# A change to a kernel

A Trainium2 kernel in raw Bass. Each change is traced through the code before it is run; then its result is given, and at the end why.

## The inputs

From the reference program:

~~~python
D_MODEL = 2048
BATCH = 1
SEQ = 1024
DEPTH = 1
CHUNK = 64
N_MEM = 256
EPS = 1e-6
A_HEADS = 16
A_KV_HEADS = 2
A_HEAD_DIM = 64
WINDOW = 128
WINDOW_CHUNKS = WINDOW // CHUNK
A_WIDTH = A_HEADS * A_HEAD_DIM
B_HEADS = 4
B_HEAD_DIM = 128
B_WIDTH = B_HEADS * B_HEAD_DIM
IDX_HEADS = 4
IDX_DIM = 64
TOPK_MAX = 256
Q_BLOCK = 128
C_HEADS = 4
C_HEAD_DIM = 128
C_WIDTH = C_HEADS * C_HEAD_DIM
MIX_WIDTH = A_WIDTH + B_WIDTH + C_WIDTH
N_BUCKETS = 32
MAX_DISTANCE = 1024
N_BIAS_HEADS = A_HEADS + B_HEADS
SPLIT_SIZES = (A_WIDTH, A_KV_HEADS * A_HEAD_DIM, A_KV_HEADS * A_HEAD_DIM,
               B_WIDTH, B_WIDTH, B_WIDTH,
               IDX_HEADS * IDX_DIM, IDX_DIM, IDX_HEADS,
               C_WIDTH, MIX_WIDTH)
IN_WIDTH = sum(SPLIT_SIZES)
kernel_name = "hybrid_chunk_causal_swa_dsa_memory_block"
_drawn_inputs = setup_inputs
def setup_inputs(seed: int = 0) -> dict:
    key = jax.random.key(seed)
    ks = jax.random.split(key, 10)
    f32 = jnp.float32
    x = jax.random.normal(ks[0], (BATCH, SEQ, D_MODEL), f32)
    mem = jax.random.normal(ks[1], (BATCH, N_MEM, D_MODEL), f32)
    g_norm = 1.0 + 0.01 * jax.random.normal(ks[2], (DEPTH, D_MODEL), f32)
    w_in = jax.random.normal(ks[3], (DEPTH, D_MODEL, IN_WIDTH), f32) * D_MODEL ** -0.5
    sinks = jax.random.normal(ks[4], (DEPTH, A_HEADS), f32)
    rel_bias = 0.5 * jax.random.normal(ks[5], (N_BUCKETS, N_BIAS_HEADS), f32)
    g_mem = 1.0 + 0.01 * jax.random.normal(ks[6], (DEPTH, D_MODEL), f32)
    w_mem_kv = jax.random.normal(ks[7], (DEPTH, D_MODEL, 2 * C_WIDTH), f32) * D_MODEL ** -0.5
    w_out = jax.random.normal(ks[8], (DEPTH, MIX_WIDTH, D_MODEL), f32) * MIX_WIDTH ** -0.5
    g_final = 1.0 + 0.01 * jax.random.normal(ks[9], (D_MODEL,), f32)
    return {"x": x, "mem": mem, "g_norm": g_norm, "w_in": w_in, "sinks": sinks,
            "rel_bias": rel_bias, "g_mem": g_mem, "w_mem_kv": w_mem_kv,
            "w_out": w_out, "g_final": g_final}
def setup_inputs(seed=0):
    import zlib
    import numpy as np
    out = dict(_drawn_inputs(seed))
    spreads = {}
    factors = {'g_norm': 8.0, 'sinks': 8.0, 'g_mem': 8.0, 'g_final': 5.571}
    for name, (base, spread) in spreads.items():
        noise = np.random.default_rng([zlib.crc32(name.encode()), seed]).standard_normal(out[name].shape)
        drawn = base * np.exp(spread * noise) if base else spread * noise
        out[name] = __import__('jax').numpy.asarray(drawn.astype(out[name].dtype))
    for name, factor in factors.items():
        out[name] = (out[name] * factor).astype(out[name].dtype)
    return out
~~~

## The kernel

This version passes the check below. Parts that the changes do not touch are left out, as marked.

~~~python
import math
from contextlib import ExitStack
import concourse.bass as bass
from concourse import mybir
F32 = mybir.dt.float32
F32R = mybir.dt.float32r
BF16 = mybir.dt.bfloat16
ALU = mybir.AluOpType
ACT = mybir.ActivationFunctionType
AX = mybir.AxisListType
P = 128
SEQ, D = 1024, 2048
KT = D // P
NB = SEQ // P
NMEM = 256
EPS = 1e-6
CHUNK = 64
TOPK = 256
ROUNDS = TOPK // 8
NBUCKET, MAXDIST = 32, 1024
AH, BH, CH = 16, 4, 4
A_SCALE = 64 ** -0.5
BC_SCALE = 128 ** -0.5
MASKED = -3.0e38
TAKEN = -3.3e38
BELOW_MASKED = -3.2e38
C_AQ, C_AK, C_AV = 0, 1024, 1152
C_BQ, C_BK, C_BV = 1280, 1792, 2304
C_IQ, C_IK = 2816, 3072
C_CQ, C_GATE = 3140, 3652
IKW = 68
MEM_TILES = 8
T_AK, T_AV, T_IQ, T_IK, T_Q0 = 8, 9, 10, 12, 13
T_LOOP = 14
T_B = T_LOOP + 24
T_BHEAD = T_B + 2
T_ALL = T_BHEAD + 13
N_OUT = 4 * T_ALL
B_POS = [0, 3, 6, 10, 14, 18, 22, 26]
B_LAST = [0, 2, 4, 6, 9, 12, 15, 18]
def bucket_edges():
    half, exact = NBUCKET // 2, NBUCKET // 4
    def bucket(rel):
        n = abs(rel)
        if n < exact:
            b = n
        else:
            b = min(half - 1, exact + int(math.log(n / exact) / math.log(MAXDIST / exact) * (half - exact)))
        return b + (half if rel > 0 else 0)
    out, first = [], -(SEQ - 1)
# ... lines 51 to 55 left out
def mix_tile(m):
    return m + 12 if m < 4 else m - 4
class Semaphores:
    def __init__(self, sem):
# ... lines 60 to 68 left out
        self.ta_done = sem("ta_done")
        self.ident_zero = sem("ident_zero")
        self.ident_ready = sem("ident_ready")
        self.zeroed = sem("zeroed")
# ... lines 73 to 84 left out
        self.w_low = sem("w_low")
        self.w_used = sem("w_used")
        self.pg_free = sem("pg_free")
        self.pq_free = sem("pq_free")
        self.stage_ready = sem("stage_ready")
        self.v_turned = sem("v_turned")
        self.kz_copied = sem("kz_copied")
        self.kz_moved = sem("kz_moved")
        self.kz1_copied = sem("kz1_copied")
        self.kz1_moved = sem("kz1_moved")
        self.ikz_copied = sem("ikz_copied")
        self.ikz_moved = sem("ikz_moved")
        self.iwT_ready = sem("iwT_ready")
# ... lines 98 to 113 left out
        self.biasA_loaded = sem("biasA_loaded")
        self.sink_ready = sem("sink_ready")
        self.memkv_ready = sem("memkv_ready")
        self.logits_ready = sem("logits_ready")
        self.S_biased = sem("S_biased")
        self.S_max = sem("S_max")
# ... lines 120 to 126 left out
        self.ot_copied = sem("ot_copied")
        self.yf_ready = sem("yf_ready")
        self.y_high = sem("y_high")
        self.y_low = sem("y_low")
        self.y_free = sem("y_free")
# ... lines 132 to 146 left out
def hybrid_layer(nc, x, mem, g_norm, w_in, sinks, rel_bias, g_mem, w_mem_kv, w_out, g_final, out):
    ctx = ExitStack()
    with ctx:
        def dram(name, shape, dt=F32):
            return nc.dram_tensor(name, shape, dt, kind="Internal").ap()
        VA_LEN, VB_LEN = 384, 1152
        va_dram = dram("va_dram", (AH, VA_LEN))
        vb_dram = dram("vb_dram", (BH, VB_LEN))
        ta_dram = dram("ta_dram", (AH, P, 256))
# ... lines 156 to 162 left out
        def at(name, shape, dt, offset):
            return nc.alloc_sbuf_tensor_at(name, shape, dt, offset=offset)
        def take(nbytes):
            end[0] += nbytes
            return end[0] - nbytes
        KB = 1024
# ... lines 169 to 182 left out
        SA = at("SA", [P, 3, 2, 257], F32, R3)
        SB = at("SB", [P, 2, SEQ], F32, R3)
        acc = at("acc", [P, 2, SEQ], F32, R3)
        av_stage = at("av_stage", [P, SEQ], F32, R3)
        PT = at("PT", [P, SEQ], F32, R3 + 8 * KB)
        relu_s = at("relu_s", [P, 2, SEQ], F32, R3 + 8 * KB)
        W = at("W", [P, SEQ], F32, R3 + 12 * KB)
        iwT = at("iwT", [P, SEQ], F32, R3 + 12 * KB)
        bv_stage = at("bv_stage", [P, SEQ], F32, R3 + 12 * KB)
        oT = at("oT", [P, SEQ], F32, R3 + 16 * KB)
        yf = at("yf", [P, SEQ], F32, R3 + 20 * KB)
        iq = at("iq", [P, 2, SEQ], F32, R3 + 16 * KB)
        yhi_s = at("yhi_s", [P, SEQ], F32R, R3 + 24 * KB)
# ... lines 196 to 200 left out
        q0 = at("q0", [P, SEQ], F32, R4)
        kz = at("kz", [P, 2, SEQ], F32, R4 + 4 * KB)
# ... lines 203 to 205 left out
        ak = at("ak", [P, SEQ], F32, R4 + 12 * KB)
        biasB = at("biasB", [P, SEQ], F32, R4 + 12 * KB)
        x_res = at("x_res", [P, 4, 512], F32, R4)
        R5 = take(16 * KB)
        VA = at("VA", [AH, VA_LEN], F32, R5)
        VB = at("VB", [BH, VB_LEN], F32, R5 + 2 * KB)
        mk = at("mk", [P, CH, NMEM], F32, R5)
        bk0 = at("bk0", [P, SEQ], F32, R5)
        mv = at("mv", [P, 2, CH, P], F32, R5 + 4 * KB)
        bv0 = at("bv0", [P, NB, P], F32, R5 + 4 * KB)
        gx_b = at("gx_b", [P, D], F32, R5 + 8 * KB)
        av = at("av", [P, NB, P], F32, R5 + 8 * KB)
        bv1 = at("bv1", [P, NB, P], F32, R5 + 8 * KB)
        sg = at("sg", [P, SEQ], F32, R5 + 12 * KB)
        gf_b = at("gf_b", [P, D], F32, R5)
        R6 = take(6 * KB)
        biasA = at("biasA", [P, 2, 256], F32, R6)
        maskB = at("maskB", [P, 2, SEQ], BF16, R6)
        mask_s = at("mask_s", [P, SEQ], BF16, R6 + 4 * KB)
        mv_stage = at("mv_stage", [P, NMEM], F32, R6)
        mk_now = at("mk_now", [P, NMEM], F32, R6)
        mv_now = at("mv_now", [P, 2, P], F32, R6 + KB)
        sq_junk = at("sq_junk", [P, D], BF16, R6)
# ... lines 229 to 248 left out
        def pb(name):
            return ctx.enter_context(nc.psum_tensor(name, [P, 2, 512], F32))
        PG, PQ, L, TO = pb("PG"), pb("PQ"), pb("L"), pb("TO")
        PROJ = (PG, PQ)
        T, O = TO[:, 0, :], TO[:, 1, :]
        bank = [t[:, i, :] for t in (PG, PQ, L, TO) for i in range(2)]
        def wide(t):
            return t[:, :, :].rearrange("p a b -> p (a b)")
        s = Semaphores(lambda n: ctx.enter_context(nc.semaphore(n)))
        w_loaded = [ctx.enter_context(nc.semaphore(f"w_loaded{i}")) for i in range(4)]
        x_loaded = [ctx.enter_context(nc.semaphore(f"x_loaded{i}")) for i in range(2)]
        xres_loaded = [ctx.enter_context(nc.semaphore(f"xres_loaded{i}")) for i in range(4)]
        y_loaded = [ctx.enter_context(nc.semaphore(f"y_loaded{i}")) for i in range(15)]
# ... lines 262 to 270 left out
        def _(sp):
            def chunk(n, c, src, k=4, width=P, first=False):
                if not first:
                    sp.wait_ge(s.w_low, n - 3)
                dst = w_raw[:, c, 0:512].rearrange("p (k n) -> p k n", k=k)[:, :, 0:width]
                sp.dma_start(dst, src).then_inc(w_loaded[c], 16)
            def tile(t, view, col, width=P, first=False):
                for c in range(4):
                    chunk(4 * t + c, c, view[c, :, :, bass.ds(col, width)], width=width, first=first)
# ... lines 280 to 294 left out
            skew = bass.AP(va_dram.tensor, va_dram.offset + P - 1, [[VA_LEN, AH], [-1, P], [1, 256]])
            sp.dma_start(ta_dram, skew).then_inc(s.ta_built, 16)
            sp.wait_ge(s.vb_stored, 16)
            skew = bass.AP(vb_dram.tensor, vb_dram.offset + P - 1, [[VB_LEN, BH], [-1, P], [1, SEQ]])
# ... lines 299 to 306 left out
            ta_w = ta_dram.rearrange("h p k -> p h k")
            sp.dma_start(ta_w[0:CHUNK, :, 192:256], neg_src).then_inc(s.ta_done, 16)
            sp.dma_start(ta_w[CHUNK:P, :, 0:CHUNK], neg_src).then_inc(s.ta_done, 16)
            with sp.Fori(1, MEM_TILES) as t:
                tile(t, w_mem_v, t * P)
# ... lines 312 to 316 left out
            tile(T_Q0, w_in_v, C_CQ)
            with sp.Fori(0, 3) as i:
                tile(T_LOOP + 2 * i, w_in_v, C_GATE + 12 * P + i * P)
                tile(T_LOOP + 1 + 2 * i, w_in_v, C_CQ + P + i * P)
            tile(T_LOOP + 6, w_in_v, C_GATE + 15 * P)
            tile(T_LOOP + 7, w_in_v, C_AQ)
            with sp.Fori(0, 7) as i:
                tile(T_LOOP + 8 + 2 * i, w_in_v, C_GATE + i * P)
                tile(T_LOOP + 9 + 2 * i, w_in_v, C_AQ + P + i * P)
            tile(T_LOOP + 22, w_in_v, C_GATE + 7 * P)
            tile(T_LOOP + 23, w_in_v, C_BQ)
            tile(T_B, w_in_v, C_BK)
            tile(T_B + 1, w_in_v, C_BV)
            with sp.Fori(0, 3) as h:
                tile(T_BHEAD + 4 * h, w_in_v, C_GATE + 8 * P + h * P)
                tile(T_BHEAD + 4 * h + 1, w_in_v, C_BQ + P + h * P)
                tile(T_BHEAD + 4 * h + 2, w_in_v, C_BK + P + h * P)
                tile(T_BHEAD + 4 * h + 3, w_in_v, C_BV + P + h * P)
            tile(T_BHEAD + 12, w_in_v, C_GATE + 11 * P)
            def load_y(half, m):
                cols = slice(512 * half, 512 * half + 512)
                sp.dma_start(y_hi[:, m, cols].bitcast(F32), yhi_dram[m, :, cols].bitcast(F32)).then_inc(y_loaded[m], 16)
                sp.dma_start(y_lo[:, m, cols].bitcast(F32), ylo_dram[m, :, cols].bitcast(F32)).then_inc(y_loaded[m], 16)
            def load_residual(q, col, half):
                for j in range(4):
                    if not (isinstance(q, int) and q == 0):
                        sp.wait_ge(s.out_free, 8 + 4 * (q - 1) + j + 1)
                    sp.dma_start(x_res[:, j, :], x_v[4 * half + j, :, bass.ds(col, 512)]).then_inc(xres_loaded[j], 16)
            def out_chunk(q, m, col):
                chunk(N_OUT + 16 * q + m, m % 4, w_out_v[mix_tile(m), :, bass.ds(col, 512)], k=1, width=512)
            for m in range(16):
                out_chunk(0, m, 0)
                if m == 0:
                    sp.wait_ge(s.y_free, 32 * 16)
                if m < 15:
                    if m % 4 == 0:
                        sp.wait_ge(s.w_used, 4 * T_ALL - 4 + m // 4 + 1)
                    load_y(0, m)
            sp.wait_ge(s.logits_ready, 8 * 16)
            sp.wait_ge(s.sg_ready, 1)
            load_residual(0, 0, 0)
            def out_loads(q, col, half, y_from=15):
                for m in range(16):
                    if m == 8:
                        load_residual(q, col, half)
                    out_chunk(q, m, col)
                    if m % 2 == 0 and y_from + m // 2 < 15:
                        load_y(1, y_from + m // 2)
# ... lines 365 to 372 left out
        def _(pool):
            pool.memset(ident[:, :], 0.0).then_inc(s.ident_zero, 1)
            pool.wait_ge(s.ident_zero, 1)
            pool.affine_select(out=ident[:, :], in_=ident[:, :], compare_op=ALU.not_equal, fill=1.0, base=0,
                               pattern=[[-1, P]], channel_multiplier=1).then_inc(s.ident_ready, 1)
            def low(n, c):
                pool.wait_ge(s.w_high, n + 1)
                pool.tensor_tensor(w_lo[:, c, :], w_raw[:, c, :], w_hi[:, c, :].bitcast(F32), ALU.subtract)\
                    .then_inc(s.w_low, 1)
# ... lines 382 to 386 left out
            def normalise(g, b, kind):
                pool.wait_ge(s.recip_ready, g + 1)
                if kind == "A":
                    k0 = P if b == 0 else 0
                    for e in range(2):
                        v = SA[:, b % 3, e, k0:256]
                        last = pool.tensor_tensor(v, v, rec[:, b, e:e + 1].to_broadcast([P, 256 - k0]), ALU.mult)
                else:
                    w = NMEM if kind == "C" else P * (b + 1)
                    v = SA[:, b % 3, 0, 0:w] if kind == "C" else SB[:, b % 2, 0:w]
                    last = pool.tensor_tensor(v, v, rec[:, b, 0:1].to_broadcast([P, w]), ALU.mult)
                last.then_inc(s.norm_ready, 1)
            def gated(m, pg_count):
                pool.wait_ge(s.ot_copied, 8 * m + 8)
                pool.wait_ge(s.pg_free, pg_count)
                pool.tensor_tensor(yf[:, :], oT[:, :], sg[:, :], ALU.mult).then_inc(s.yf_ready, 1)
            def y_low(m):
                pool.wait_ge(s.y_high, m + 1)
                pool.tensor_tensor(ylo_s[:, :], yf[:, :], yhi_s[:, :].bitcast(F32), ALU.subtract)\
                    .then_inc(s.y_low, 1)
            def mix(m, kind):
                for slot in range(16):
                    if slot % 2 == 0:
                        low(4 * T_LOOP + 8 * m + slot // 2 + 3, (slot // 2 + 3) % 4)
                    if 1 <= slot <= 8:
                        normalise(8 * m + slot - 1, slot - 1, kind)
                    if slot == 13:
                        gated(m, m + 8)
                    if slot == 15:
                        y_low(m)
# ... lines 417 to 420 left out
            for n in range(4 * T_B, 4 * T_BHEAD):
                low(n + 3, (n + 3) % 4)
            def head(h, pos, last=False):
                m = 12 + h
                for slot in range(24 if last else 32):
# ... lines 426 to 439 left out
            def y_last(half):
                cols = slice(512 * half, 512 * half + 512)
                pool.wait_ge(s.ot_copied, 8 * 15 + 4 + 4 * half)
                pool.wait_ge(s.sg_ready, 1)
                pool.tensor_tensor(yf[:, cols], oT[:, cols], sg[:, cols], ALU.mult).then_inc(s.yf_ready, 1)
                pool.wait_ge(s.y_high, 16 + half)
                pool.tensor_tensor(y_lo[:, 15, cols], yf[:, cols], y_hi[:, 15, cols].bitcast(F32), ALU.subtract)\
                    .then_inc(s.y_low, 1)
# ... lines 448 to 456 left out
        def store_scores(act, b):
            act.wait_ge(s.isc_done, b - 1)
            w = isc_width[b - 2]
            act.dma_start(isc_dram[b - 2, :, 0:w], acc[:, b % 2, 0:w]).then_inc(isc_stored[b % 2], 16)
        @block.scalar
        def _(act):
            def norm_root(j, e, raw):
                act.activation(sq_junk[:, :], raw, ACT.Square, accum_out=ssq[:, e:e + 1]).then_inc(s.sq_done, 1)
                act.wait_ge(s.ms_done, j + 1)
                act.activation(rms[:, e:e + 1], ms[:, e:e + 1], ACT.Sqrt).then_inc(s.rt_done, 1)
            def norm_high(j, e, dst, col):
                for kg in range(4):
                    act.wait_ge(s.turned, 4 * j + kg + 1)
                    act.activation(dst[:, 4 * kg:4 * kg + 4, bass.ds(col, P)],
                                   bank[4 * e + kg].rearrange("p (k t) -> p k t", k=4), ACT.Copy).then_inc(s.tr_hi, 1)
# ... lines 472 to 490 left out
            def high(t, c, first=False):
                act.wait_ge(w_loaded[c], 16 * t + 16)
                if not first:
                    act.wait_ge(s.w_used, 4 * t + c - 3)
                act.activation(w_hi[:, c, :], w_raw[:, c, :], ACT.Copy).then_inc(s.w_high, 1)
            def highs_ahead(t, c):
                if c == 0:
                    high(t, 3)
                else:
                    high(t + 1, c - 1)
            for c in range(3):
                high(0, c, first=True)
            def tile_highs(t):
                for c in range(4):
                    if isinstance(t, int) and t == 0 and c == 0:
                        high(0, 3, first=True)
                    else:
                        highs_ahead(t, c)
# ... lines 509 to 524 left out
            def values(t, stage, dst, count):
                p = PROJ[t % 2]
                act.wait_ge(s.w_used, 4 * t + 4)
                act.activation(stage[:, :], wide(p), ACT.Copy).then_inc(s.stage_ready, 1)
                act.wait_ge(s.v_turned, count)
                act.activation(dst[:, :, :].rearrange("p k d -> p (k d)"), wide(p), ACT.Copy)\
                   .then_inc(proj_free[t % 2], 1)
# ... lines 532 to 548 left out
            act.wait_ge(s.ikz_copied, 1)
            act.dma_start(ikz[CHUNK:P, 1, :], ikz[0:CHUNK, 0, :]).then_inc(s.ikz_moved, 16)
            act.wait_ge(s.iw_turned, 1)
            for slot in range(8):
# ... lines 553 to 565 left out
            act.wait_ge(s.w_used, 4 * T_Q0 + 4)
            act.activation(q0[:, :], wide(PQ), ACT.Copy).then_inc(s.pq_free, 1)
            act.wait_ge(s.isc_st0, 48)
            act.wait_ge(s.isc_st1, 48)
            def gate_exp(m, t):
                act.wait_ge(s.w_used, 4 * t + 4)
                act.activation(sg[:, :], wide(PG), ACT.Exp, scale=-1.0).then_inc(s.gate_exp, 1)
            def probs(g, b, kind):
                act.wait_ge(s.neg_ready, g + 1)
# ... lines 575 to 588 left out
            def turned_probs(g, b, kind):
                act.wait_ge(s.pt_ready, g + 1)
                a, z = (0, 256) if kind == "C" else (256 if b == 0 else 0, 512)
                act.activation(PT[:, a:z], T[:, a:z], ACT.Copy).then_inc(s.pt_copied, 1)
            def head_out(g, b):
                act.wait_ge(s.ot_ready, g + 1)
                act.activation(oT[:, P * b:P * b + P], O[:, 0:P], ACT.Copy).then_inc(s.ot_copied, 1)
            def y_high(m):
                act.wait_ge(s.yf_ready, m + 1)
                act.wait_ge(s.y_free, 32 * m + 32)
                act.activation(yhi_s[:, :], yf[:, :], ACT.Copy).then_inc(s.y_high, 1)
            def y_row(dst, m):
                return dst[bass.ds(m, 1), :, :].rearrange("o p t -> (o p) t").bitcast(F32)
            def y_store(m):
                act.wait_ge(s.y_low, m + 1)
                act.dma_start(y_row(yhi_dram, m), yhi_s[:, :].bitcast(F32)).then_inc(s.y_free, 16)
                act.dma_start(y_row(ylo_dram, m), ylo_s[:, :].bitcast(F32)).then_inc(s.y_free, 16)
            def mix(m, kind, pair=None, width=0):
                for slot in range(17):
                    if slot == 0 and kind == "A":
                        act.wait_ge(s.ta_done, 32)
                        act.wait_ge(s.S_max, 8 * m)
                        act.dma_start(biasA[:, :, :], ta_dram[bass.ds(2 * (m - 4), 2), :, :]
                                      .rearrange("h p k -> p h k")).then_inc(s.biasA_loaded, 16)
                    if slot == 0 and kind == "C":
                        act.activation(mk_now[:, :], mk[:, bass.ds(m, 1), :].rearrange("p o n -> p (o n)"), ACT.Copy)
                        act.activation(mv_now[:, :, :], mv[:, :, bass.ds(m, 1), :].rearrange("p k o d -> p k (o d)"),
                                       ACT.Copy).then_inc(s.memkv_ready, 1)
                    if 4 <= slot <= 11:
                        turned_probs(8 * m + slot - 4, slot - 4, kind)
                    if 5 <= slot <= 12:
                        head_out(8 * m + slot - 5, slot - 5)
                    if 1 <= slot <= 8:
                        probs(8 * m + slot - 1, slot - 1, kind)
                    if slot == 1 and pair is not None:
                        act.wait_ge(s.mask_done, pair + 1)
                        act.dma_start(mask_dram[pair, :, 0:width], mask_s[:, 0:width]).then_inc(s.mask_stored, 16)
                        act.dma_start(W[:, 0:width], isc_dram[pair, :, 0:width]).then_inc(s.W_loaded, 16)
                    if slot % 2 == 0 and slot < 16:
                        c = slot // 2
                        highs_ahead(T_LOOP + 2 * m + c // 4, c % 4)
                    if slot == 8:
                        gate_exp(m, T_LOOP + 2 * m)
                act.wait_ge(s.w_used, 4 * (T_LOOP + 2 * m + 2))
                act.activation(q0[:, :], wide(PQ), ACT.Copy).then_inc(s.pq_free, 1)
                y_high(m)
                y_store(m)
            for kind, lo, width in (("C", 0, 512), ("A", 2, 768), ("A", 4, 1024)):
                if lo == 4:
                    act.activation(kz[CHUNK:P, 1, :], ak[CHUNK:P, :], ACT.Copy).then_inc(s.kz1_copied, 1)
                    act.dma_start(kz[0:CHUNK, 0, :], ak[CHUNK:P, :]).then_inc(s.kz_moved, 16)
                if lo == 0:
                    act.wait_ge(s.kz_moved, 16)
                with act.Fori(lo, lo + 2) as pair:
                    mix(2 * pair, kind, pair, width)
                    mix(2 * pair + 1, kind)
            act.wait_ge(s.mask_done, 7)
            act.dma_start(mask_dram[6, :, :], mask_s[:, :]).then_inc(s.mask_stored, 16)
            tile_highs(T_B)
            act.wait_ge(s.w_used, 4 * T_B + 4)
            act.activation(bk0[:, :], wide(PG), ACT.Copy).then_inc(s.pg_free, 1)
            tile_highs(T_B + 1)
            def stage_values(t):
                act.wait_ge(s.w_used, 4 * t + 4)
                act.activation(bv_stage[:, :], wide(PQ), ACT.Copy).then_inc(s.stage_ready, 1)
            stage_values(T_B + 1)
            act.wait_ge(s.mask_stored, 16 * 7)
            def head(h, pos):
                m = 12 + h
                last = h == BH - 1
                def load_mask(b):
                    src = mask_dram[max(0, b - 1), :, P:3 * P] if b == 1 else mask_dram[max(0, b - 1), :, 0:P * (b + 1)]
                    act.dma_start(maskB[:, b % 2, 0:P * (b + 1)], src).then_inc((s.mask_ld0, s.mask_ld1)[b % 2], 16)
                act.wait_ge(s.S_max, 8 * m)
                if h == 0:
                    act.wait_ge(s.tb_built, 16)
                act.dma_start(biasB[:, :], tb_dram[h]).then_inc(s.biasB_loaded, 16)
                load_mask(0)
                load_mask(1)
                for slot in range(25 if last else 33):
                    if slot == 2:
                        act.wait_ge(s.v_turned, 6 + h)
                        act.activation((bv0, bv1)[h % 2][:, :, :].rearrange("p k d -> p (k d)"), wide(PQ), ACT.Copy)\
                           .then_inc(s.pq_free, 1)
                    for b in range(NB):
                        two = b >= 4
                        if slot == pos[b] + 4:
                            act.wait_ge(s.bpt_ready, 12 * h + (2 * b - 4 if two else b) + 1)
                            n = P * min(4, b + 1)
                            act.activation(PT[:, 0:n], T[:, 0:n], ACT.Copy).then_inc(s.bpt_copied, 1)
                        if slot == pos[b] + 5 and two:
                            act.wait_ge(s.bpt_ready, 12 * h + 2 * b - 4 + 2)
                            n = P * (b - 3)
                            act.activation(PT[:, 512:512 + n], T[:, 0:n], ACT.Copy).then_inc(s.bpt_copied, 1)
                        if slot == pos[b] + 6:
                            head_out(8 * m + b, b)
# ... lines 685 to 688 left out
                    if last and slot == 8:
                        gate_exp(m, T_BHEAD + 4 * h)
                        act.activation(gate_last[:, :], wide(PG), ACT.Copy).then_inc(s.pg_free, 1)
                    if slot % 2 == 0 and slot < (8 if last else 32):
                        c = slot // 2
# ... lines 694 to 701 left out
                    if slot == 16 and not last:
                        act.wait_ge(s.w_used, 4 * (T_BHEAD + 4 * h + 2))
                        act.activation((q0, q1)[(h + 1) % 2][:, :], wide(PQ), ACT.Copy).then_inc(s.pq_free, 1)
                    if slot == 24 and not last:
                        act.wait_ge(s.w_used, 4 * (T_BHEAD + 4 * h + 3))
                        act.activation((bk0, bk1)[(h + 1) % 2][:, :], wide(PG), ACT.Copy).then_inc(s.pg_free, 1)
                if last:
                    y_last(1)
                else:
                    stage_values(T_BHEAD + 4 * h + 3)
                    y_high(m)
                    y_store(m)
            def y_last(half):
                act.wait_ge(s.yf_ready, 16 + half)
                cols = slice(512 * half, 512 * half + 512)
                act.activation(y_hi[:, 15, cols], yf[:, cols], ACT.Copy).then_inc(s.y_high, 1)
            for h in range(BH - 1):
                head(h, B_POS)
            head(BH - 1, B_LAST)
            def roots(half):
                act.wait_ge(s.fin_ms, half + 1)
                act.activation(rms[:, 0:4], ms[:, 0:4], ACT.Sqrt).then_inc(s.fin_rt, 1)
            def store_out(half):
                for j in range(4):
                    act.wait_ge(s.fin_done, 4 * half + j + 1)
                    act.dma_start(out_v[4 * half + j], h_res[:, j, :]).then_inc(s.out_stored, 16)
            def squares(q, n):
                for j in range(4):
                    act.wait_ge(s.out_free, 8 + 4 * q + j + 1)
                    act.activation(sq_junk[:, 512 * j:512 * j + 512], h_res[:, j, bass.ds(n * 512, 512)], ACT.Square,
                                   accum_out=ssq[:, bass.ds(4 * j + n, 1)]).then_inc(s.sq_out, 1)
            def out_n(q, n, first=False, last=False):
                for k in range(3, 16 if last else 19):
                    high(T_ALL + 4 * q + k // 4, k % 4)
                    if k == 7:
                        squares(q - 1, 3 if first else n - 1)
                    if k == 8 and first:
                        roots(0)
                    if k == 12 and first:
                        store_out(0)
# ... lines 742 to 752 left out
        def _(dve):
            def carry():
                dve.memset(pace[:, :], 0.0)
# ... lines 756 to 774 left out
            def normed(j, e, raw, g):
                dve.wait_ge(s.sq_done, j + 1)
                dve.tensor_scalar(ms[:, e:e + 1], ssq[:, e:e + 1], 1.0 / D, EPS, ALU.mult, ALU.add)\
                   .then_inc(s.ms_done, 1)
                dve.wait_ge(s.rt_done, j + 1)
                dve.reciprocal(rstd[:, e:e + 1], rms[:, e:e + 1]).then_inc(s.rstd_done, 1)
                refine(slice(e, e + 1), 4 * j)
                dve.scalar_tensor_tensor(out=raw, in0=raw, scalar=rstd[:, e:e + 1], in1=g, op0=ALU.mult,
                                         op1=ALU.mult).then_inc(s.normed, 1)
            def refine(cols, done):
                dve.wait_ge(s.rstd_done, done + 1)
                dve.tensor_tensor(rfix[:, cols], rstd[:, cols], rstd[:, cols], ALU.mult).then_inc(s.rstd_done, 1)
                dve.wait_ge(s.rstd_done, done + 2)
                carry()
                dve.scalar_tensor_tensor(out=rfix[:, cols], in0=rfix[:, cols], scalar=-0.5, in1=ms[:, cols],
                                         op0=ALU.mult, op1=ALU.mult).then_inc(s.rstd_done, 1)
                dve.wait_ge(s.rstd_done, done + 3)
                carry()
                dve.scalar_tensor_tensor(out=rstd[:, cols], in0=rfix[:, cols], scalar=1.5, in1=rstd[:, cols],
                                         op0=ALU.add, op1=ALU.mult).then_inc(s.rstd_done, 1)
                dve.wait_ge(s.rstd_done, done + 4)
            def norm_low(j, e, hi, lo, col):
                for kg in range(4):
                    dve.wait_ge(s.tr_hi, 4 * j + kg + 1)
                    dve.tensor_tensor(lo[:, 4 * kg:4 * kg + 4, bass.ds(col, P)],
                                      bank[4 * e + kg].rearrange("p (k t) -> p k t", k=4),
                                      hi[:, 4 * kg:4 * kg + 4, bass.ds(col, P)].bitcast(F32), ALU.subtract)\
                       .then_inc(s.tr_lo, 1)
# ... lines 803 to 866 left out
            ROUNDS_AT = [[max(0, slot - 2) for slot in range(17)]]
# ... lines 868 to 871 left out
            def negated(g, b, n, scale):
                dve.wait_ge(s.S_max, g + 1)
                dve.tensor_scalar(neg[:, b, 0:n], mx[:, b, 0:n], -scale, None, ALU.mult).then_inc(s.neg_ready, 1)
            def maxima(m, b, kind):
                g = 8 * m + b
                dve.wait_ge(s.logits_ready, g + 1)
                if kind == "C":
                    dve.tensor_reduce(mx[:, b, 0:1], L[:, b % 2, 0:NMEM], AX.X, ALU.max).then_inc(s.S_max, 1)
                    negated(g, b, 1, BC_SCALE)
                else:
                    k0 = P if b == 0 else 0
                    if b == 0:
                        dve.wait_ge(s.biasA_loaded, 16 * (m - 3))
                    dve.tensor_copy(SA[:, b % 3, :, 256:257].rearrange("p e o -> p (e o)"), sink_now[:, :])
                    for e in range(2):
                        last = dve.tensor_tensor_reduce(SA[:, b % 3, e, k0:256], L[:, b % 2, 256 * e + k0:256 * e + 256],
                                                        biasA[:, e, k0:256], 1.0, sink_now[:, e:e + 1], ALU.add,
                                                        ALU.max, mx[:, b, e:e + 1])
                    last.then_inc(s.S_max, 1)
                    negated(g, b, 2, A_SCALE)
            def reciprocals(g, b, n):
                dve.wait_ge(s.probs_ready, g + 1)
                dve.reciprocal(rec[:, b, 0:n], den[:, b, 0:n]).then_inc(s.recip_ready, 1)
            def silu(m, part, gate=wide(PG), done=s.pg_free):
                if part == 0:
                    dve.wait_ge(s.gate_exp, m + 1)
                    dve.tensor_scalar(sg[:, :], sg[:, :], 1.0, None, ALU.add).then_inc(s.gate_step, 1)
                elif part < 3:
                    if part == 1:
                        dve.wait_ge(s.gate_step, 3 * m + 1)
                    v = sg[:, 512 * part - 512:512 * part]
                    dve.reciprocal(v, v).then_inc(s.gate_step, 1)
                else:
                    dve.wait_ge(s.gate_step, 3 * m + 3)
                    dve.tensor_tensor(sg[:, :], gate, sg[:, :], ALU.mult).then_inc(done, 1)
            def mix(m, kind, pair, second, width):
                if kind == "A":
                    dve.wait_ge(s.S_max, 8 * m)
                    dve.tensor_copy(sink_now[:, :], sinks8[:, bass.ds(2 * (m - 4), 2)]).then_inc(s.sink_ready, 1)
                    dve.wait_ge(s.sink_ready, m - 2)
                for slot in range(16):
                    if slot < 8:
                        maxima(m, slot, kind)
                    for n in range(ROUNDS_AT[second][slot], ROUNDS_AT[second][slot + 1]):
                        choose(pair, n, width)
                    if 1 <= slot <= 8:
                        reciprocals(8 * m + slot - 1, slot - 1, 2 if kind == "A" else 1)
                    if 9 <= slot <= 12:
                        silu(m, slot - 9)
            for kind, lo, width in (("C", 0, 512), ("A", 2, 768), ("A", 4, 1024)):
                if lo == 2:
                    dve.wait_ge(s.sink_ready, 1)
                with dve.Fori(lo, lo + 2) as pair:
                    mix(2 * pair, kind, pair, False, width)
                    mix(2 * pair + 1, kind, pair, True, width)
            def head(h, pos):
                m = 12 + h
                for slot in range(32):
                    if slot in pos:
# ... lines 931 to 940 left out
                        dve.tensor_tensor_reduce(SB[:, b % 2, 0:w], SB[:, b % 2, 0:w], maskB[:, b % 2, 0:w], 1.0,
                                                 MASKED, ALU.add, ALU.max, mx[:, b, 0:1]).then_inc(s.S_max, 1)
                        negated(g, b, 1, BC_SCALE)
                    if slot - 1 in pos:
# ... lines 945 to 984 left out
        def _(pe):
            def turn(u, b, srcs, inc):
                for i, src in enumerate(srcs):
                    last = pe.transpose(b[:, P * i:P * i + P], src, ident[:, :])
                last.then_inc(inc, 1)
            def norm_turn(j, e, raw, first=False):
                pe.wait_ge(s.normed, j + 1)
                for kg in range(4):
                    if not first:
                        pe.wait_ge(s.tr_lo, 4 * j + kg - 7)
                    turn(0, bank[4 * e + kg], [raw[:, P * (4 * kg + i):P * (4 * kg + i) + P] for i in range(4)], s.turned)
# ... lines 996 to 1002 left out
            def three(dst, hi, lo, rhs_hi, rhs_lo, start, stop):
                for d, r in zip(dst, rhs_hi):
                    pe.matmul(d, hi, r, start=start, stop=False)
                for d, r in zip(dst, rhs_lo):
                    pe.matmul(d, hi, r, start=False, stop=False)
                for d, r in zip(dst, rhs_hi):
                    last = pe.matmul(d, lo, r, start=False, stop=stop)
                return last
            def begin(t, e, half_t):
                if not (isinstance(t, int) and t < 2):
                    pe.wait_ge(proj_free[e], half_t)
            def mem_tile(t, e, half_t):
                begin(t, e, half_t)
                for c in range(4):
                    pe.wait_ge(s.w_low, 4 * t + c + 1)
                    for i in range(4):
                        k = 4 * c + i
                        last = three([PROJ[e][:, 0, 0:NMEM]], w_hi[:, c, P * i:P * i + P], w_lo[:, c, P * i:P * i + P],
                                     [memT_hi[:, k, :]], [memT_lo[:, k, :]], k == 0, k == 15)
                    last.then_inc(s.w_used, 1)
# ... lines 1023 to 1036 left out
            def turn_values(e, stage, count, n=NB):
                pe.wait_ge(s.stage_ready, count)
                p = wide(PROJ[e])
                for i in range(n):
                    last = pe.transpose(p[:, P * i:P * i + P], stage[:, P * i:P * i + P], ident[:, :])
                last.then_inc(s.v_turned, 1)
# ... lines 1043 to 1059 left out
            for j in range(8):
                slot_of(T_Q0, 1, T_Q0 // 2, j)
                if j == 0:
                    pe.wait_ge(s.ikz_copied, 1)
                    pe.wait_ge(s.ikz_moved, 16)
                    pe.wait_ge(s.zeroed, 2)
                for u in range(3 * j, 3 * j + 3):
                    b, h = 2 + u // 4, u % 4
# ... lines 1068 to 1071 left out
                    dst = wide(L if u % 2 == 0 else TO)
                    for a in range(0, P * (b + 1), 512):
                        z = min(a + 512, P * (b + 1))
                        last = pe.matmul(dst[:, a:z], iq[:, h // 2, P * b:P * b + P], ikz[:, h % 2, a:z],
                                         start=True, stop=True)
                    last.then_inc(s.idx_ready, 1)
            def logits(m, b, kind):
                if kind == "C":
                    if b == 0:
                        pe.wait_ge(s.pq_free, m + 7)
                        pe.wait_ge(s.memkv_ready, m + 1)
                    if b >= 2:
                        pe.wait_ge(s.probs_ready, 8 * m + b - 1)
                    last = pe.matmul(L[:, b % 2, 0:NMEM], q0[:, P * b:P * b + P], mk_now[:, :], start=True, stop=True)
                else:
                    if b == 0:
                        pe.wait_ge(s.pq_free, m + 7)
                    if b >= 2:
                        pe.wait_ge(s.S_max, 8 * m + b - 1)
                    k0 = P if b == 0 else 0
                    a = P * (b - 1) + k0
                    dst = L[:, b % 2, :].rearrange("p (e k) -> p e k", e=2)[:, :, k0:256]
                    last = pe.matmul(dst, q0[:, P * b:P * b + P], kz[:, :, a:P * (b + 1)], start=True, stop=True)
                last.then_inc(s.logits_ready, 1)
            def turn_probs(m, b, kind):
                pe.wait_ge(s.norm_ready, 8 * m + b + 1)
                for kt in range(1 if kind == "A" and b == 0 else 0, 2):
                    for e in range(2 if kind == "A" else 1):
                        i = 2 * kt + e if kind == "A" else kt
                        last = pe.transpose(T[:, P * i:P * i + P], SA[:, b % 3, e, P * kt:P * kt + P], ident[:, :])
                last.then_inc(s.pt_ready, 1)
            def weigh(m, b, kind, group):
                pe.wait_ge(s.pt_copied, 8 * m + b + 1)
                if b >= 1:
# ... lines 1106 to 1118 left out
            def mix(m, kind, group):
                for slot in range(16):
                    t = T_LOOP + 2 * m + slot // 8
                    slot_of(t, slot // 8, m + 7, slot % 8)
                    if 4 <= slot <= 11:
                        weigh(m, slot - 4, kind, group)
                    if 3 <= slot <= 10:
                        turn_probs(m, slot - 3, kind)
                    if slot <= 7:
                        logits(m, slot, kind)
            with pe.Fori(0, 4) as m:
                mix(m, "C", 0)
            pe.wait_ge(s.kz_moved, 16)
            pe.wait_ge(s.zeroed, 1)
            with pe.Fori(4, 8) as m:
                mix(m, "A", 0)
            pe.wait_ge(s.kz1_copied, 1)
            pe.wait_ge(s.kz_moved, 32)
            with pe.Fori(8, 12) as m:
                mix(m, "A", 1)
            for t in (T_B, T_B + 1):
                for j in range(8):
                    slot_of(t, t % 2, t // 2, j)
            def out_step(q, e, half, k):
# ... lines 1143 to 1207 left out
            def out_tile(q, e, half):
                pe.wait_ge(s.out_free, 4 * q + 4)
                for k in range(16):
                    out_step(q, e, half, k)
# ... lines 1212 to 1219 left out
_INS = ["x", "mem", "g_norm", "w_in", "sinks", "rel_bias", "g_mem", "w_mem_kv", "w_out", "g_final"]
_OUTS = [((1, SEQ, D), "float32")]
def kernel(**inputs):
# ... lines 1223 to 1228 left out
    for name in _INS:
        a = _np.ascontiguousarray(inputs[name])
        arrays[f"in_{name}_dram"] = a
        args.append(nc.dram_tensor(f"in_{name}_dram", a.shape, _mybir.dt.from_np(a.dtype), kind="ExternalInput").ap())
    for i, (shape, dtype) in enumerate(_OUTS):
        dt = _mybir.dt.from_np(_np.dtype(dtype))
        args.append(nc.dram_tensor(f"out_{i}_dram", shape, dt, kind="ExternalOutput").ap())
# ... lines 1236 to 1240 left out
~~~

## The check

Each version is built for the chip and then run in the instruction-level simulator with its race detector on. The run must end, and the outputs must be finite and agree with the reference within bounds. A version can fail by a data race, a semaphore race, a deadlock, NaN or inf, wrong values, a read of memory that it has not written, or a refusal by the build. The simulator fills memory that was never written with NaN and refuses most reads of bytes that still belong to an earlier tile.

## Change 1, to the kernel above

~~~diff
--- before.py
+++ after.py
@@ -88,7 +88,6 @@
         self.pq_free = sem("pq_free")
         self.stage_ready = sem("stage_ready")
         self.v_turned = sem("v_turned")
-        self.kz_copied = sem("kz_copied")
         self.kz_moved = sem("kz_moved")
         self.kz1_copied = sem("kz1_copied")
         self.kz1_moved = sem("kz1_moved")
@@ -212,6 +211,7 @@
         mk = at("mk", [P, CH, NMEM], F32, R5)
         bk0 = at("bk0", [P, SEQ], F32, R5)
         mv = at("mv", [P, 2, CH, P], F32, R5 + 4 * KB)
+        kz1 = at("kz1", [P, 2, SEQ], F32, R5)
         bv0 = at("bv0", [P, NB, P], F32, R5 + 4 * KB)
         gx_b = at("gx_b", [P, D], F32, R5 + 8 * KB)
         av = at("av", [P, NB, P], F32, R5 + 8 * KB)
@@ -219,7 +219,7 @@
         sg = at("sg", [P, SEQ], F32, R5 + 12 * KB)
         gf_b = at("gf_b", [P, D], F32, R5)
         R6 = take(6 * KB)
-        biasA = at("biasA", [P, 2, 256], F32, R6)
+        biasA = at("biasA", [P, 2, 256], F32, R6 + 2 * KB)
         maskB = at("maskB", [P, 2, SEQ], BF16, R6)
         mask_s = at("mask_s", [P, SEQ], BF16, R6 + 4 * KB)
         mv_stage = at("mv_stage", [P, NMEM], F32, R6)
@@ -320,10 +320,17 @@
                 tile(T_LOOP + 1 + 2 * i, w_in_v, C_CQ + P + i * P)
             tile(T_LOOP + 6, w_in_v, C_GATE + 15 * P)
             tile(T_LOOP + 7, w_in_v, C_AQ)
+            sp.wait_ge(s.ta_done, 32)
+            def window_bias(i):
+                sp.wait_ge(s.S_max, 8 * i + 32)
+                sp.dma_start(biasA[:, :, :], ta_dram[bass.ds(2 * i, 2), :, :].rearrange("h p k -> p h k"))\
+                  .then_inc(s.biasA_loaded, 16)
             with sp.Fori(0, 7) as i:
                 tile(T_LOOP + 8 + 2 * i, w_in_v, C_GATE + i * P)
+                window_bias(i)
                 tile(T_LOOP + 9 + 2 * i, w_in_v, C_AQ + P + i * P)
             tile(T_LOOP + 22, w_in_v, C_GATE + 7 * P)
+            window_bias(7)
             tile(T_LOOP + 23, w_in_v, C_BQ)
             tile(T_B, w_in_v, C_BK)
             tile(T_B + 1, w_in_v, C_BV)
@@ -346,8 +353,8 @@
                 chunk(N_OUT + 16 * q + m, m % 4, w_out_v[mix_tile(m), :, bass.ds(col, 512)], k=1, width=512)
             for m in range(16):
                 out_chunk(0, m, 0)
-                if m == 0:
-                    sp.wait_ge(s.y_free, 32 * 16)
+                if m in (0, 14):
+                    sp.wait_ge(s.y_free, 32 * (15 if m == 0 else 16))
                 if m < 15:
                     if m % 4 == 0:
                         sp.wait_ge(s.w_used, 4 * T_ALL - 4 + m // 4 + 1)
@@ -400,6 +407,8 @@
                 pool.wait_ge(s.ot_copied, 8 * m + 8)
                 pool.wait_ge(s.pg_free, pg_count)
                 pool.tensor_tensor(yf[:, :], oT[:, :], sg[:, :], ALU.mult).then_inc(s.yf_ready, 1)
+                pool.wait_ge(s.y_free, 32 * m + 32)
+                pool.tensor_tensor(yhi_s[:, :], oT[:, :], sg[:, :], ALU.mult).then_inc(s.y_high, 1)
             def y_low(m):
                 pool.wait_ge(s.y_high, m + 1)
                 pool.tensor_tensor(ylo_s[:, :], yf[:, :], yhi_s[:, :].bitcast(F32), ALU.subtract)\
@@ -593,23 +602,16 @@
             def head_out(g, b):
                 act.wait_ge(s.ot_ready, g + 1)
                 act.activation(oT[:, P * b:P * b + P], O[:, 0:P], ACT.Copy).then_inc(s.ot_copied, 1)
-            def y_high(m):
-                act.wait_ge(s.yf_ready, m + 1)
-                act.wait_ge(s.y_free, 32 * m + 32)
-                act.activation(yhi_s[:, :], yf[:, :], ACT.Copy).then_inc(s.y_high, 1)
             def y_row(dst, m):
                 return dst[bass.ds(m, 1), :, :].rearrange("o p t -> (o p) t").bitcast(F32)
             def y_store(m):
                 act.wait_ge(s.y_low, m + 1)
                 act.dma_start(y_row(yhi_dram, m), yhi_s[:, :].bitcast(F32)).then_inc(s.y_free, 16)
                 act.dma_start(y_row(ylo_dram, m), ylo_s[:, :].bitcast(F32)).then_inc(s.y_free, 16)
-            def mix(m, kind, pair=None, width=0):
+            def mix(m, kind, pair=None, width=0, first=False):
                 for slot in range(17):
-                    if slot == 0 and kind == "A":
-                        act.wait_ge(s.ta_done, 32)
-                        act.wait_ge(s.S_max, 8 * m)
-                        act.dma_start(biasA[:, :, :], ta_dram[bass.ds(2 * (m - 4), 2), :, :]
-                                      .rearrange("h p k -> p h k")).then_inc(s.biasA_loaded, 16)
+                    if slot == 3 and not first:
+                        y_store(m - 1)
                     if slot == 0 and kind == "C":
                         act.activation(mk_now[:, :], mk[:, bass.ds(m, 1), :].rearrange("p o n -> p (o n)"), ACT.Copy)
                         act.activation(mv_now[:, :, :], mv[:, :, bass.ds(m, 1), :].rearrange("p k o d -> p k (o d)"),
@@ -631,17 +633,16 @@
                         gate_exp(m, T_LOOP + 2 * m)
                 act.wait_ge(s.w_used, 4 * (T_LOOP + 2 * m + 2))
                 act.activation(q0[:, :], wide(PQ), ACT.Copy).then_inc(s.pq_free, 1)
-                y_high(m)
-                y_store(m)
-            for kind, lo, width in (("C", 0, 512), ("A", 2, 768), ("A", 4, 1024)):
-                if lo == 4:
-                    act.activation(kz[CHUNK:P, 1, :], ak[CHUNK:P, :], ACT.Copy).then_inc(s.kz1_copied, 1)
-                    act.dma_start(kz[0:CHUNK, 0, :], ak[CHUNK:P, :]).then_inc(s.kz_moved, 16)
-                if lo == 0:
-                    act.wait_ge(s.kz_moved, 16)
+            act.wait_ge(s.kz_moved, 16)
+            for m in range(4):
+                mix(m, "C", pair=m // 2 if m % 2 == 0 else None, width=512, first=m == 0)
+            act.wait_ge(s.zeroed, 3)
+            act.activation(kz1[CHUNK:P, 1, :], ak[CHUNK:P, :], ACT.Copy).then_inc(s.kz1_copied, 1)
+            act.dma_start(kz1[0:CHUNK, 0, :], ak[CHUNK:P, :]).then_inc(s.kz1_moved, 16)
+            for lo, width in ((2, 768), (4, 1024)):
                 with act.Fori(lo, lo + 2) as pair:
-                    mix(2 * pair, kind, pair, width)
-                    mix(2 * pair + 1, kind)
+                    mix(2 * pair, "A", pair, width)
+                    mix(2 * pair + 1, "A")
             act.wait_ge(s.mask_done, 7)
             act.dma_start(mask_dram[6, :, :], mask_s[:, :]).then_inc(s.mask_stored, 16)
             tile_highs(T_B)
@@ -666,6 +667,8 @@
                 load_mask(0)
                 load_mask(1)
                 for slot in range(25 if last else 33):
+                    if slot == 3:
+                        y_store(m - 1)
                     if slot == 2:
                         act.wait_ge(s.v_turned, 6 + h)
                         act.activation((bv0, bv1)[h % 2][:, :, :].rearrange("p k d -> p (k d)"), wide(PQ), ACT.Copy)\
@@ -709,8 +712,6 @@
                     y_last(1)
                 else:
                     stage_values(T_BHEAD + 4 * h + 3)
-                    y_high(m)
-                    y_store(m)
             def y_last(half):
                 act.wait_ge(s.yf_ready, 16 + half)
                 cols = slice(512 * half, 512 * half + 512)
@@ -921,6 +922,9 @@
             for kind, lo, width in (("C", 0, 512), ("A", 2, 768), ("A", 4, 1024)):
                 if lo == 2:
                     dve.wait_ge(s.sink_ready, 1)
+                    dve.wait_ge(s.memkv_ready, 4)
+                    dve.memset(kz1[CHUNK:P, 0, :], 0.0)
+                    dve.memset(kz1[0:CHUNK, 1, :], 0.0).then_inc(s.zeroed, 1)
                 with dve.Fori(lo, lo + 2) as pair:
                     mix(2 * pair, kind, pair, False, width)
                     mix(2 * pair + 1, kind, pair, True, width)
@@ -1075,7 +1079,7 @@
                         last = pe.matmul(dst[:, a:z], iq[:, h // 2, P * b:P * b + P], ikz[:, h % 2, a:z],
                                          start=True, stop=True)
                     last.then_inc(s.idx_ready, 1)
-            def logits(m, b, kind):
+            def logits(m, b, kind, group):
                 if kind == "C":
                     if b == 0:
                         pe.wait_ge(s.pq_free, m + 7)
@@ -1091,7 +1095,7 @@
                     k0 = P if b == 0 else 0
                     a = P * (b - 1) + k0
                     dst = L[:, b % 2, :].rearrange("p (e k) -> p e k", e=2)[:, :, k0:256]
-                    last = pe.matmul(dst, q0[:, P * b:P * b + P], kz[:, :, a:P * (b + 1)], start=True, stop=True)
+                    last = pe.matmul(dst, q0[:, P * b:P * b + P], (kz, kz1)[group][:, :, a:P * (b + 1)], start=True, stop=True)
                 last.then_inc(s.logits_ready, 1)
             def turn_probs(m, b, kind):
                 pe.wait_ge(s.norm_ready, 8 * m + b + 1)
@@ -1125,7 +1129,7 @@
                     if 3 <= slot <= 10:
                         turn_probs(m, slot - 3, kind)
                     if slot <= 7:
-                        logits(m, slot, kind)
+                        logits(m, slot, kind, group)
             with pe.Fori(0, 4) as m:
                 mix(m, "C", 0)
             pe.wait_ge(s.kz_moved, 16)
@@ -1133,7 +1137,7 @@
             with pe.Fori(4, 8) as m:
                 mix(m, "A", 0)
             pe.wait_ge(s.kz1_copied, 1)
-            pe.wait_ge(s.kz_moved, 32)
+            pe.wait_ge(s.kz1_moved, 16)
             with pe.Fori(8, 12) as m:
                 mix(m, "A", 1)
             for t in (T_B, T_B + 1):
~~~

### Trace

1. Hunks, in order.
- `kz_copied` is deleted.
- `kz1` [P,2,SEQ] F32 (8 KiB) is added at R5, over `mk`, `mv`, `bk0`, `bv0`.
- `biasA` (2 KiB) moves to R6+2 KiB.
- SP gains a `ta_done` wait and `window_bias(i)`.
- SP's `y_free` wait becomes 480 at m=0 and 512 at m=14.
- Pool's `gated` also writes `yhi_s` and increments `y_high`.
- ACT loses `y_high(m)` and the `biasA` load. `y_store(m-1)` moves to slot 3 of the next mix or head.
- ACT's C mixes are unrolled, and the group-1 keys go to `kz1` with `kz1_copied` and `kz1_moved`.
- DVE zeroes two quarters of `kz1` and increments `zeroed`.
- PE's `logits` takes `group` and waits `kz1_moved` 16.

2. Names. No printed line uses `s.kz_copied` except its definition. Lines 98 to 113 and 532 to 548 are left out, so a hidden use cannot be excluded. `kz1_moved` was already defined. `logits` has one printed call, and it passes `group`.

3. `biasA` bytes. It now covers R6+2048 to R6+4096. `mk_now` and `mv_now` end at R6+2048, and `mask_s` starts at R6+4096. It shares bytes with `sq_junk` and `maskB[:,1,:]`. The norm's `sq_junk` writes long precede `S_max` 32. `load_mask(1)` for head 0 follows `act.wait_ge(s.S_max, 8 * m)` with 96, after DVE's last `biasA` read. DVE had waited `biasA_loaded` 128 by then, so the last load had landed too.

4. `biasA` counts. i=0 waits `S_max` 32, loads rows 0 and 1, and brings `biasA_loaded` to 16. DVE at m=4 waits 16*(4-3)=16. i=3 (m=7) waits 56, loads rows 6 and 7, and gives 64 against 16*4. i=7 (m=11) waits 88, loads rows 14 and 15, and gives 128 against 16*8. Each load starts only after all maxima of the previous m, and those maxima consumed the earlier load. So two loads never share the semaphore in flight.

5. Can SP block the weights that `S_max` needs? At `window_bias(0)` SP has issued tiles through T_LOOP+8. Mix 3 uses T_LOOP+6 and +7. ACT's last look-ahead there is c=7, `high(t + 1, c - 1)` = tile T_LOOP+8, chunk 2, which is already issued. The first chunk of T_LOOP+9 is wanted at ACT slot 2 of mix 4, when `S_max` 32 no longer depends on it. For i=7, SP has issued through T_LOOP+22, and mix 10 looks ahead to T_LOOP+22 chunk 2. There is no cycle. `ta_done` 32 comes from SP's own two earlier DMAs, and the wait precedes the first read of `ta_dram`.

6. `kz1` over `mk` and `mv`. The last printed readers are ACT's copies at slot 0 of mix 3, ending with `.then_inc(s.memkv_ready, 1)`. DVE waits `memkv_ready` 4 before the memsets. They write partitions 64–127 of plane 0 and 0–63 of plane 1. ACT waits `zeroed` 3, then writes partitions 64–127 of plane 1, and its DMA fills 0–63 of plane 0. The four quarters are disjoint and cover the tensor. The DMA also follows the old `mk` reads, through `memkv_ready` to DVE to `zeroed`.

7. Is 3 the right `zeroed` count? PE waits 2 before using `ikz` and 1 before `kz`, which fits two earlier increments. The incrementing lines are left out. With two of them, 3 is met only by the new memset. The first memset carries no increment, but the Trainium skill's PSUM page calls the VectorE queue strict FIFO, and the increment is on the later memset.

8. PE's read of `kz1` at m=8 follows `kz1_copied` 1 and `kz1_moved` 16. The zeros reach PE through `zeroed`, ACT and `kz1_copied`. The layout matches the former second `kz` fill: upper `ak` in plane 0 at partitions 0–63 and in plane 1 at 64–127. `ak` shares bytes with `biasB`, loaded after `S_max` 96 and so after PE used the moved keys. `kz_moved` now stops at 16, and both remaining waits ask for 16.

9. End of `kz1`. ACT writes `bk0` after `w_used` reaches 4*T_B+4. Those matmuls follow mix 11's logits in PE order, and the TensorE page states that matmuls complete in program order. `bv0` comes later still, behind `v_turned`.

10. Pool's split. `yhi_s` is F32R and receives the product directly. The value is the same `oT*sg` that `yf` holds, rounded on output instead of by a separate ACT copy, and `y_low` subtracts that actual `yhi_s`. All operands are SBUF. `y_low(m)` waits `y_high` m+1, the completion of the later Pool product. The GPSIMD page warns only about reading partitions that another core wrote. Here each core reads its own partitions of `yf` and `yhi_s`.

11. Do `oT` and `sg` survive until the second product? ACT no longer waits `yf_ready` m+1. In mix m+1 its first `oT` write is `head_out` at slot 5 and its `sg` write is at slot 8. `y_store(m)` at slot 3 waits `y_low` m+1, which follows both products. In heads, `head_out` starts at pos 0 + 6 = 6. The gate's `w_used` condition belongs to the tile consumed in the first eight slots, so the non-last `gate_exp`, in left-out lines, is expected no earlier than slot 8. The last head prints slot 8.

12. Can ACT slot 3 and Pool slot 13 lock each other? Pool's `gated(m)` waits `y_free` 32*m+32, so it needs store m-1. ACT issues that at slot 3 of mix m, on `y_low` m. Pool reaches that in mix m-1, where its last `low` needs tile T_LOOP+2m chunk 2, raised by ACT at slot 14 of mix m-1. At m=0 the wait is 32. The old ACT wait was the same 32, hence increments from a left-out place. At m=4 it is 160, store 3 included. At m=12, store 11 goes out at slot 3 of head 0, and Pool's tail of mix 11 needs nothing after it. In heads the old `y_store(m)` at the end already required `y_low(m)` before ACT's next head.

13. `y_free` on SP. The initial 32 plus stores 0–13 is 480. Store 14 is issued only after Pool passed `y_free` 480 in `gated(14)`, so no increment of it can fill the 480. Loads m=0–13 touch rows already stored. At m=14, 512 includes store 14, issued at slot 3 of head 3. The `w_used` waits guarding the destination are unchanged.

14. `y_high` ownership. Pool gives 15 increments, then ACT two. ACT's come after `yf_ready` 16, which Pool raises after its own fifteenth `y_high`. Pool's `head` is partly left out, and its use of `gated` is inferred from the `pg_count` argument.

15. ACT's unrolled mixes. m=0 and m=2 carry pairs 0 and 1 with width 512, as before, and `first` holds only at m=0. In the A loops m=4 stores row 3. `mk_now` for m+1 is still written after the `w_used` wait at the end of mix m, past PE slot 15 and thus past the last `weigh`.

16. Weighing. No certain fault appears on the printed lines. The residual risks are the left-out `zeroed` count, a hidden `kz_copied` use and Pool's hidden `head`. The riskiest new access is Pool's late second read of `oT` and `sg`, closed by `act.wait_ge(s.y_low, m + 1)` in `y_store` at slot 3, ahead of `head_out` and `gate_exp`. The forecast is that the version will pass.

Verdict before the run: it passes the check (chance of passing: 86 in 100).

### Result

The version passed the check.

## Why change 1 passed

A near version failed with a data race:

~~~text
RaceCondition: Single-core race (core 0)
WRITE(biasA_97) without proper synchronization with prior op READ(mv_now_102) which is PE instruction #2031, but this WRITE is only synchronized with PE instructions through #2002. The current op is SDMA packets on HWDGE queue of SP (qSPDynamicHW) engines 0,1,2,3,4,5,6,7,8,9,10,11,12,13,14,15 (#113 on engine 0).
Prior Instruction I-7757 :  PE Matmult wait:S[ot_copied]>=R[PE_tmp_7689] out=[dt.float32@TO_set+512:[[1024, 128], [1, 128]]] in=[dt.float32@PT_64_set:[[1024, 128], [1, 128]], dt.float32@mv_now_102_set:[[256, 128], [1, 128]]] start_tensor_calc=True stop_tensor_calc=False tile_size=(128, 128) tile_position=(0, 0) 
[cut]
~~~

From that version to this one:

~~~diff
--- before.py
+++ after.py
@@ -220,5 +220,5 @@
         gf_b = at("gf_b", [P, D], F32, R5)
         R6 = take(6 * KB)
-        biasA = at("biasA", [P, 2, 256], F32, R6)
+        biasA = at("biasA", [P, 2, 256], F32, R6 + 2 * KB)
         maskB = at("maskB", [P, 2, SEQ], BF16, R6)
         mask_s = at("mask_s", [P, SEQ], BF16, R6 + 4 * KB)
~~~

The easiest place to break was the `biasA` load. The wait that SP now takes for its destination is `sp.wait_ge(s.S_max, 8 * i + 32)`; the `w_low` waits of the weight tiles ahead of it reach no further into PE's work. At i=0 that is 32: the maxima of mix 3 are done, but PE issues `weigh` for blocks 4 to 7 of that mix after the last `logits`, and those matmuls read `mv_now`.

The address keeps it right. `mk_now` fills R6 to R6+1024 and `mv_now` R6+1024 to R6+2048. `biasA` at `R6 + 2 * KB` fills R6+2048 to R6+4096, and `mask_s` starts at R6+4096.

The near version differs only in having `biasA` at R6, over both buffers. Its message names that pair: the SP queue's WRITE of `biasA_97` against a PE matmul's READ of `mv_now_102`, with the write ordered only after earlier PE instructions.

The old kernel had `biasA` at R6 too. There ACT issued the load in mix 4, after `act.wait_ge(s.w_used, 4 * (T_LOOP + 2 * m + 2))` at the end of mix 3. PE reaches that count with the last chunk of the tile that slots 8 to 15 consume, taken to be at slot 15 since `slot_of` is left out, past the last `weigh` at slot 11. Moving the load to SP dropped that order.

The deciding rule comes from the message and the code: a DMA write needs a wait covering every earlier reader of its bytes on another engine.

The trace in hindsight. The forecast was right. Step 3 decided it, by placing `biasA` at R6+2048 to R6+4096 with "`mk_now` and `mv_now` end at R6+2048". It never said that the new `S_max` 32 wait leaves the `mv_now` reads of mix 3 open, so the protection was recorded as a layout fact. Step 16 ranked the `oT` and `sg` reads as riskiest instead.



Steps 2, 7, 11, 12 and 14 rested on left-out lines: a hidden `kz_copied` use, the two earlier `zeroed` increments, the non-last `gate_exp` slot, the initial 32 of `y_free`, and Pool's `head`. The pass shows that none of them hid a fault that the build or the simulator reports, not what those lines say; behaviour on a chip was not run.

To carry over. When a load moves to another engine's queue behind an earlier semaphore, list every buffer sharing its destination bytes and check that the new wait covers their last readers, here PE's `weigh` as well as DVE's maxima; if not, add a wait that does or make the byte ranges disjoint.
